# A change to a kernel

A Trainium2 kernel in raw Bass. Each change is traced through the code before it is run; then its result is given, and at the end why.

## The inputs

From the reference program:

~~~python
D_MODEL = 1024
BATCH = 1
SEQ = 512
DEPTH = 1
DEC_BATCH = 1
DEC_SEQ = 64
PAST_LEN = 512
CHUNK = 64
SSM_WIDTH = D_MODEL
SSM_GROUP = 16
SSM_GROUPS = SSM_WIDTH // SSM_GROUP
SSM_STATE = 64
N_HEADS = 16
HEAD_DIM = 64
N_KV_HEADS = 4
Q_PER_KV = N_HEADS // N_KV_HEADS
ATT_WIDTH = N_HEADS * HEAD_DIM
KV_WIDTH = N_KV_HEADS * HEAD_DIM
WINDOW = 128
WIN_CHUNKS = WINDOW // CHUNK
N_MEM = 256
X_HEADS = 4
X_HEAD_DIM = D_MODEL // X_HEADS
X_WIDTH = X_HEADS * X_HEAD_DIM
D_FF = 4 * D_MODEL
EPS = 1e-6
NEG_INF = -1e30
OFF_Q = SSM_WIDTH
OFF_K = OFF_Q + ATT_WIDTH
OFF_V = OFF_K + KV_WIDTH
OFF_GS = OFF_V + KV_WIDTH
OFF_GA = OFF_GS + D_MODEL
IN_WIDTH = OFF_GA + D_MODEL
kernel_name = "hybrid_s5_swa_streaming_step"
~~~

The reference program's inputs, by name, type and shape:

~~~text
x_prompt: float32 [1, 512, 1024]
x_sample: float32 [1, 64, 1024]
mem_prompt: float32 [1, 256, 1024]
cache_win_k: float32 [1, 1, 128, 4, 64]
cache_win_v: float32 [1, 1, 128, 4, 64]
state_ssm_re: float32 [1, 1, 64, 64]
state_ssm_im: float32 [1, 1, 64, 64]
cache_mem_k: float32 [1, 1, 256, 4, 256]
cache_mem_v: float32 [1, 1, 256, 4, 256]
norm_mix_pre: float32 [1, 1024]
norm_mix_post: float32 [1, 1024]
w_in: float32 [1, 1024, 4608]
ssm_a_re: float32 [1, 64, 64]
ssm_a_im: float32 [1, 64, 64]
ssm_log_dt: float32 [1, 64]
ssm_b_re: float32 [1, 64, 64, 16]
ssm_b_im: float32 [1, 64, 64, 16]
ssm_c_re: float32 [1, 64, 16, 64]
ssm_c_im: float32 [1, 64, 16, 64]
ssm_d: float32 [1, 1024]
w_glu: float32 [1, 1024, 1024]
attn_sinks: float32 [1, 16]
p_ssm: float32 [1, 1024, 1024]
p_att: float32 [1, 1024, 1024]
w_out: float32 [1, 1024, 1024]
norm_x_pre: float32 [1, 1024]
norm_x_post: float32 [1, 1024]
norm_mem: float32 [1, 1024]
w_xq: float32 [1, 1024, 1024]
w_xk: float32 [1, 1024, 1024]
w_xv: float32 [1, 1024, 1024]
w_xo: float32 [1, 1024, 1024]
norm_ff_pre: float32 [1, 1024]
norm_ff_post: float32 [1, 1024]
w_ff1: float32 [1, 1024, 4096]
w_ff2: float32 [1, 4096, 1024]
~~~

## The kernel

This version passes the check below. Parts that the changes do not touch are left out, as marked.

~~~python
import math
from contextlib import ExitStack
import concourse.bass as bass
from concourse import mybir
F32 = mybir.dt.float32
F32R = mybir.dt.float32r
I32 = mybir.dt.int32
ACT = mybir.ActivationFunctionType
ALU = mybir.AluOpType
AX = mybir.AxisListType
P = 128
D = 1024
KT = D // P
TP, TS = 512, 64
TT = TP + TS
HT = TT // 2
EPS = 1e-6
NMEM = 256
CH = 64
NKV, HD = 4, 64
KV = NKV * HD
PAIRS = 32
SB = 4
NB = TT // SB
NBP = TP // SB
PB = 4
MAGIC = 1.5 * 2.0 ** 23
TWO_PI = 2 * math.pi
# ... lines 29 to 31 left out
T_Z, T_PATT, T_GLU, T_PSSM, T_WOUT = 0, 36, 44, 52, 60
T_XK, T_XV, T_XQ, T_XO, T_FF = 68, 76, 84, 92, 100
QUARTERS = 4
T_END = T_FF + 16 * QUARTERS
AHEAD = 3
SSM_SLABS = {m: list(range(12 + 3 * m, 15 + 3 * m)) for m in range(8)}
G_MIX_PRE, G_MIX_POST, G_X_PRE, G_X_POST, G_MEM, G_FF_PRE, G_FF_POST, G_D = range(8)
VEC_ROWS = ("norm_mix_pre", "norm_mix_post", "norm_x_pre", "norm_x_post", "norm_mem", "norm_ff_pre", "norm_ff_post",
            "ssm_d")
class Chain:
    def __init__(self, eng, sem):
        self.eng, self.sem, self.base, self.k, self.i, self.per = eng, sem, 0, 0, None, 0
    def __call__(self, ins):
        self.k += 1
        ins.then_inc(self.sem, 1)
        self.eng.wait_ge(self.sem, self.base + self.k + (0 if self.i is None else self.i * self.per))
    def enter(self, i, first, per):
        self.base += self.k - first * per
        self.k, self.i, self.per, self.first = 0, i, per, first
    def leave(self, end):
        assert self.k == self.per, (self.k, self.per)
        self.base += end * self.per
        self.k, self.i = 0, None
def build(nc, a):
    ds = bass.ds
    ctx = ExitStack()
    with ctx:
        def at(off, name, shape, dt=F32):
            with ExitStack() as s:
                if off:
                    s.enter_context(nc.sbuf_tensor(f"below_{name}", [P, off // 4], F32))
                return s.enter_context(nc.sbuf_tensor(name, shape, dt))
# ... lines 64 to 112 left out
        def nxt(name, shape, dt=F32):
            n = 4
            for s in shape[1:]:
                n *= s
            r = at(off[0], name, shape, dt)
            off[0] += (n + 31) // 32 * 32
            return r
# ... lines 120 to 196 left out
        gp = ctx.enter_context(nc.psum_tensor("gp", [P, 4, 512], F32))
        sp_ = ctx.enter_context(nc.psum_tensor("sp", [P, 4, 512], F32))
        x_copy = nc.dram_tensor("x_scratch", (P, KT * TT), F32).ap()
        gates = nc.dram_tensor("gates_scratch", (16, P, TT), F32).ap()
        def att_slab(k):
            return q4[:, k // 2, :, (k % 2) * CH:(k % 2 + 1) * CH]
# ... lines 203 to 205 left out
        def by_time(ap):
            return ap.rearrange("p (s c) -> p c s", s=SB)
        def sem(name):
            return ctx.enter_context(nc.semaphore(name))
# ... lines 210 to 340 left out
        UNITS = ("h", 0, 1, 2, 3)
# ... lines 342 to 344 left out
        PAIR = {"g0": gp[:, 0:2], "g1": gp[:, 2:4], "s": sp_[:, 2:4]}
        X_TILES = {(0, 4): 0, (1, 2): 1, (1, 5): 2, (2, 2): 3, (2, 5): "h"}
        def o_tile(u, c):
            return oh[:, c, :] if u == "h" else oT[:, u, 512 * c:512 * c + 512]
        def s_tile(u):
            return s1h[:] if u == "h" else s1[:, u, :]
        row_ps = [sp_[:, 0:2], sp_[:, 2:4], gp[:, 2:4], sp_[:, 0:2], sp_[:, 2:4]]
        IN_X0, IN_ATT, IN_Y, IN_Y2, IN_MIX, IN_X1, IN_X2, IN_FF = (8 * n for n in range(8))
        N_RAW = 16
        ACT_BEFORE = {T_Z: 0, T_PATT: 36, T_GLU: 36, T_PSSM: 44, T_WOUT: 44, T_XK: 52, T_XQ: 68}
        DVE_BEFORE = {T_Z: 0, T_PATT: 0, T_GLU: 8, T_PSSM: 8, T_WOUT: 16, T_XK: 16, T_XQ: 16, T_XO: 24, T_FF: 32}
        TG = 96
        NTG = TT // TG
        ADDS = {1: 0, 2: 7, 3: 14, 5: 21}
        XD = {1: 0, 3: 8, 5: 16}
        SUM_BANK = {1: 0, 2: 0, 3: 2, 4: 2, 5: 2}
        SQUARES = {1: 0, 2: 8, 3: 16, 4: 24, 5: 32}
        block = ctx.enter_context(nc.Block())
        @block.sync
        def _(sp):
            def load_w(t, s, src):
                if not isinstance(t, int) or t >= 2:
                    sp.wait_ge(wl_done, t - 1)
                sp.dma_start(wraw[s][:], src).then_inc(w_loaded[s], 16)
# ... lines 369 to 396 left out
            for t0, name in ((T_PATT, "p_att"), (T_GLU, "w_glu"), (T_PSSM, "p_ssm"), (T_WOUT, "w_out"), (T_XK, "w_xk"),
                             (T_XV, "w_xv"), (T_XQ, "w_xq"), (T_XO, "w_xo")):
                for j in range(8):
                    load_w(t0 + j, j % 2, w_of[name][:, :, j * P:(j + 1) * P])
                    if t0 == T_PATT and j >= 3:
                        load_gate = j - 3
                        if load_gate == 0:
# ... lines 404 to 410 left out
                        sp.dma_start(gate[:, load_gate % 2], gates[8 + load_gate]).then_inc(gate_loaded[load_gate % 2], 16)
                    if t0 == T_GLU and j < 7:
                        n = 5 + j
                        sp.wait_ge(gsig_ready, n - 1)
                        sp.dma_start(gate[:, n % 2], gates[8 + n if n < 8 else n - 8]).then_inc(gate_loaded[n % 2], 16)
                    if (t0 == T_PSSM and j >= 6) or (t0 == T_WOUT and j < 2):
                        n = (6 + j if t0 == T_PSSM else 14 + j)
                        sp.wait_ge(gsig_ready, n - 1)
                        sp.dma_start(gate[:, n % 2], gates[n - 8]).then_inc(gate_loaded[n % 2], 16)
                    if t0 == T_WOUT and j in (0, 3):
                        i = j // 3
                        if i == 1:
                            sp.wait_ge(memr_used, 1)
                        sp.dma_start(memr[:], a["mem_prompt"][0, i * P:(i + 1) * P, :]).then_inc(mem_loaded[i], 16)
                    if t0 == T_XO and j == 5:
                        sp.wait_ge(gemm_done, T_XO + 1)
                        sp.dma_start(gff[:], a["norm_ff_post"][0].partition_broadcast(P)).then_inc(gff_loaded, 16)
                    if t0 == T_XK and j == 4:
                        sp.wait_ge(gemm_done, T_XK)
                        sp.dma_start(smk[:], a["cache_mem_k"][0, 0].rearrange("(m p) h d -> p m (h d)", p=P)).then_inc(smk_loaded, 16)
# ... lines 431 to 450 left out
        def _(pool):
# ... lines 452 to 463 left out
            def bk(ap, shape):
                return ap.unsqueeze(len(ap.shape)).broadcast_to(shape)
            def phase_args(m):
                sh = [P, PB, NB]
                th = bk(thl[:, 0, ds(PB * m, PB)], sh)
                tl = bk(thl[:, 1, ds(PB * m, PB)], sh)
                ci = cidx[:].unsqueeze(1).broadcast_to(sh)
                e0 = earg[:, 0].rearrange("p (j c) -> p j c", j=PB)
                e1 = earg[:, 1].rearrange("p (j c) -> p j c", j=PB)
                g.tensor_tensor(e1, ci, tl, ALU.mult)
                seq(g.tensor_tensor(e0, ci, th, ALU.mult))
                pool.wait_ge(turns_ready, m + 1)
                seq(g.tensor_tensor(e0, e0, turns[:], ALU.subtract))
                g.tensor_tensor(e0, e0, e1, ALU.add).then_inc(earg_ready, 1)
# ... lines 478 to 509 left out
            def e_table(m):
                if m >= 2:
                    pool.wait_ge(h_ready, m - 1)
                pool.wait_ge(trig_ready, m + 1)
                e0 = earg[:, 0].rearrange("p (j c) -> p j c", j=PB)
                e1 = earg[:, 1].rearrange("p (j c) -> p j c", j=PB)
                g.tensor_tensor(ei[m % 2][:], e0, e1, ALU.mult).then_inc(e_ready, 1)
                pool.wait_ge(e_ready, m + 1)
# ... lines 518 to 547 left out
            def add_square(n, k):
                pool.wait_ge(sq_ready, SQUARES[n] + k + 1)
                g.tensor_tensor(acc[:], acc[:], sq[:, k % 2], ALU.add).then_inc(sq_used, 1)
                pool.wait_ge(sq_used, ADDS[n] + k)
            def add_x(first, k):
                pool.wait_ge(x_part, first + k + 1)
                g.tensor_tensor(x[:, k, :], x[:, k, :], raw[:, k % 2, :], ALU.add).then_inc(x_done, 1)
# ... lines 555 to 566 left out
            def gain(u, c):
                if c == 0:
                    pool.wait_ge(ssq_ready, u + 1)
                else:
                    pool.wait_ge(ff2_evac, 37 + u)
                g.tensor_tensor(o_tile(u, c), o_tile(u, 0) if c == 0 else s_tile(u), gff[:, 512 * c:512 * c + 512], ALU.mult) \
                 .then_inc(gained, 1)
            pool.wait_ge(gff_loaded, 16)
            for c in range(2):
                for u in range(4):
                    gain(u, c)
                    if c and u == 2:
                        pool.wait_ge(th_ready, 1)
                        y = oh[0:TS].rearrange("p c x -> p (c x)")
                        g.tensor_tensor(y, y, xT[0:TS, 4, :], ALU.add).then_inc(yh_ready, 1)
        @block.scalar
        def _(act):
            seq = Chain(act, act_seq)
            s_ = nc.scalar
            def split_h(t, j):
                w, s = j % 2, j % 4
                act.wait_ge(w_loaded[w], 8 * (t - w) + 16)
                if not isinstance(t, int) or t >= 4:
                    act.wait_ge(gemm_done, t - 3)
                s_.activation(wH[s][:], wraw[w][:], ACT.Copy).then_inc(wh_done, 1)
            def result(j):
                return gp[:, 2 * (j % 2):2 * (j % 2) + 2, 0:HT]
            def halves(ap):
                return ap.rearrange("p (h c) -> p h c", h=2)
# ... lines 596 to 600 left out
            def row_root(i):
                n = tok[i][1]
                act.wait_ge(x_loaded[i], 16)
                seq(s_.activation(xsq[i][0:n, :], xin[0:n, i, :], ACT.Square, accum_out=xss[0:n, 0, i:i + 1]))
                s_.activation(xss[0:n, 1, i:i + 1], xss[0:n, 0, i:i + 1], ACT.Sqrt, bias=eps[0:n, 0:1], scale=1.0 / D) \
                  .then_inc(xr_ready, 1)
            def row_h(i):
                t0, n = tok[i]
                act.wait_ge(xnt_ps, i + 1)
                last = s_.activation(aH[:, :, t0:t0 + n].rearrange("p (b k) q -> p b k q", b=2),
                                     row_ps[i].rearrange("p b (k q) -> p b k q", k=4)[:, :, :, 0:n], ACT.Copy)
                last.then_inc(xh_done, 1) if i < 4 else last.then_inc(in_h, KT)
# ... lines 613 to 624 left out
            def square(n, src, k):
                if k == 0:
                    if n > 1:
                        act.wait_ge(sum_ps, n - 1)
                    s_.activation(acc[:], src, ACT.Square).then_inc(sq_ready, 1)
                else:
                    if k > 2:
                        act.wait_ge(sq_used, ADDS[n] + k - 2)
                    s_.activation(sq[:, k % 2], src, ACT.Square).then_inc(sq_ready, 1)
            def square_for_pe(src, k):
                if k >= 2:
                    act.wait_ge(x4_used, k - 1)
                s_.activation(sq[:, k % 2], src, ACT.Square).then_inc(sq_ready, 1)
            def root(n):
                act.wait_ge(sum_ps, n)
                s_.activation(rms[0:TG, 0, 0:NTG], sp_[0:TG, SUM_BANK[n], HT:HT + NTG], ACT.Sqrt, bias=eps[0:TG, 0:1], scale=1.0 / D) \
                  .then_inc(root_ready, 1)
            def keep_rstd(n, i):
                act.wait_ge(rstd_ps, n)
                s_.activation(halves(rs[:]), sp_[:, 0:2, 0:HT], ACT.Copy).then_inc(rs_ready, 1)
            def cut_x(gain, k):
                s_.activation(aH[:, k, :], x[:, k, :], ACT.Copy, scale=gains[:, 8 * gain + k:8 * gain + k + 1]).then_inc(in_h, 1)
            n_raw = [0]
            def cut_h(dst, src):
                n_raw[0] += 1
                act.wait_ge(raw_ready, n_raw[0])
                s_.activation(dst, src, ACT.Copy).then_inc(in_h, 1)
# ... lines 652 to 668 left out
            def whole_turns(m):
                act.wait_ge(earg_ready, m) if m else act.wait_ge(thl_ready, 1)
                for j in range(PB):
                    last = s_.activation(turns[:, j, :], cidx[:], ACT.Identity, bias=magic[:, 0:1],
                                         scale=thl[:, 0, PB * m + j:PB * m + j + 1])
                seq(last)
                s_.activation(turns[:], turns[:], ACT.Identity, bias=magic[:, 1:2]).then_inc(turns_ready, 1)
            def trig(m):
                act.wait_ge(earg_ready, m + 1)
                if m >= 2:
                    act.wait_ge(h_ready, m - 1)
                for j in range(PB):
                    s_.activation(rho[m % 2][:, j, :], cmask[:], ACT.Copy, scale=thl[:, 2, PB * m + j:PB * m + j + 1])
                seq(s_.activation(earg[:, 1], earg[:, 0], ACT.Abs))
                s_.activation(er[m % 2][:].rearrange("p j c -> p (j c)"), earg[:, 1], ACT.Sin, scale=-TWO_PI, bias=halfpi[:, 0:1])
                s_.activation(earg[:, 1], earg[:, 1], ACT.Sin, scale=-math.pi, bias=halfpi[:, 0:1])
                s_.activation(earg[:, 0], earg[:, 0], ACT.Sin, scale=math.pi).then_inc(trig_ready, 1)
# ... lines 686 to 722 left out
            def xt_copy(m):
                act.wait_ge(tab_ps, m + 1)
                s_.activation(xt[:].rearrange("p c (a s) q -> p (c a) (s q)", a=2), sp_[:, :, 0:2 * P], ACT.Copy).then_inc(xtab_cp, 1)
                if m >= 2:
                    act.wait_ge(y_ps, m - 1)
                s_.activation(toep[m % 2][:].rearrange("p (b c) -> p b c", b=2), sp_[:, 0:2, T0:T0 + 64], ACT.Copy).then_inc(toep_cp, 1)
            def evac_gate(t, j, n):
                act.wait_ge(gemm_done, t + 1)
                if not isinstance(n, int) or n >= 2:
                    act.wait_ge(gate_stored[j % 2], 8 * (n - j % 2))
                s_.activation(halves(sq[:, j % 2]), result(j), ACT.Copy).then_inc(evac_act, 1)
                act.wait_ge(evac_act, t + 1)
                act.dma_start(gates[ds(n, 1)].rearrange("o p c -> p (o c)"), sq[:, j % 2]).then_inc(gate_stored[j % 2], 16)
            def z_out(t):
                if t < 20:
                    evac_z(t, t)
                else:
                    evac_gate(t, t, t - 20)
            def ssm_step(m):
                for i, t in enumerate(SSM_SLABS[m]):
                    split_h(t + AHEAD, t + AHEAD)
                    z_out(t)
                    if i == 0 and m < 6:
                        whole_turns(m + 2)
                    if i == 1 and m < 7:
                        xt_copy(m + 1)
                if m < 6:
                    trig(m + 2)
# ... lines 751 to 777 left out
            def soften(n, b, c0, half):
                if half == 0:
                    act.wait_ge(m_ready, n + 1)
                for i in range(4 * half, 4 * half + 4):
                    last = s_.activation(sc[b][:, i, c0:192], sc[b][:, i, c0:192], ACT.Exp, bias=negm[:, b, i:i + 1],
                                         accum_out=den[:, b, i:i + 1])
                if half:
                    last.then_inc(p_ready, 1)
                    s_.activation(esink[:, b, :], esink[:, b, :], ACT.Exp).then_inc(es_ready, 1)
            def band_step(n, b, wide=True, c0=0):
                for h in range(2):
                    if wide:
                        act.wait_ge(pt_ps, 2 * n + h + 1)
                        s_.activation(pta[b][:, 4 * h:4 * h + 4, :],
                                      sp_[:, 0, :].rearrange("p (i c) -> p i c", i=4), ACT.Copy).then_inc(pta_cp, 1)
                    if c0 is not None:
                        soften(n + 1, 1 - b, c0, h)
                act.wait_ge(inv_ps, n + 1)
                if not isinstance(n, int) or n:
                    act.wait_ge(att_done, n)
                s_.activation(inv[:].rearrange("p r c -> p (r c)"), sp_[:, 3, :], ACT.Copy).then_inc(inv_cp, 1)
# ... lines 799 to 822 left out
            def gate_sig(n):
                act.wait_ge(gate_loaded[n % 2], 16 * (n // 2 + 1))
                if n >= 2:
                    act.wait_ge(evac_dve, n - 1)
                s_.activation(gsig[:, n % 2], gate[:, n % 2], ACT.Sigmoid).then_inc(gsig_ready, 1)
# ... lines 828 to 850 left out
            def mem_norm(i):
                act.wait_ge(mem_loaded[i], 16)
                if i == 1:
                    act.wait_ge(mm_ps, 1)
                seq(s_.activation(memn[:], memr[:], ACT.Square, accum_out=memss[:, i:i + 1]))
                s_.activation(memss[:, 2 + i:3 + i], memss[:, i:i + 1], ACT.Sqrt, bias=eps[:, 0:1], scale=1.0 / D) \
                  .then_inc(mn_ready, 1)
            def mem_cut(i):
                act.wait_ge(mm_ps, i + 1)
                for k in range(KT):
                    last = s_.activation(mmH[:, k, i * P:(i + 1) * P], sp_[:, 2 + k // 4, (k % 4) * P:(k % 4 + 1) * P],
                                         ACT.Copy, scale=gains[:, 8 * G_MEM + k:8 * G_MEM + k + 1])
                last.then_inc(mmh_done, 1)
# ... lines 864 to 875 left out
            def evac_mem(t, j):
                act.wait_ge(gemm_done, t + 1)
                if t >= T_XV + 2:
                    act.wait_ge(kvt_ps, t - T_XK - 1)
                dst = mkT[:, j, :] if t < T_XV else mvT[:, j % 2, :]
                s_.activation(dst, gp[:, 2 * (j % 2), 0:NMEM], ACT.Copy).then_inc(evac_act, 1)
# ... lines 882 to 902 left out
            def cross_soft(i):
                n = tok[i][1]
                act.wait_ge(xm_ready, i + 1)
                if i >= 2:
                    act.wait_ge(xpt_ps, 2 * i - 2)
                for h in range(4):
                    last = s_.activation(pc[i % 2][0:n, h, :], gp[0:n, 2 * (i % 2) + h // 2, (h % 2) * NMEM:(h % 2 + 1) * NMEM],
                                         ACT.Exp, bias=negm[0:n, i % 2, h:h + 1], scale=1.0 / 16,
                                         accum_out=den[0:n, i % 2, h:h + 1])
                last.then_inc(xp_ready, 1)
# ... lines 913 to 942 left out
            def square_unit(u, c):
                if u == "h":
                    act.wait_ge(fold_ps, c + 1)
                    return s_.activation(dump[0:TS, 5 * c + 4, :], sp_[0:TS, 2 + c, :], ACT.Square, accum_out=tst[0:TS, c, 4:5])
                act.wait_ge(ff2_evac, 32 + 5 * c + u)
                return s_.activation(dump[:, 5 * c + u, :], o_tile(u, 0) if c == 0 else s_tile(u), ACT.Square,
                                     accum_out=tst[:, c, u:u + 1])
            def root_unit(i, n):
                s_.activation(tst[0:n, 3, i:i + 1], tst[0:n, 1, i:i + 1], ACT.Sqrt, bias=tst[0:n, 2, i:i + 1], scale=1.0 / D) \
                  .then_inc(root5_ready, 1)
            def x_copy_tok(u, n):
                act.wait_ge(xtok_ps, n + 1)
                if u == "h":
                    s_.activation(xT[0:TS, 4, :].rearrange("p (b c) -> p b c", b=2), sp_[0:TS, 0:2, :], ACT.Copy).then_inc(xtok_cp, 1)
                else:
                    s_.activation(xT[:, u, :].rearrange("p (b c) -> p b c", b=2), sp_[:, 0:2, :], ACT.Copy).then_inc(xtok_cp, 1)
# ... lines 959 to 987 left out
        def _(dve):
            seq = Chain(dve, dve_seq)
            v = nc.vector
            def split_l(t, j):
                w, s = j % 2, j % 4
                dve.wait_ge(wh_done, t + 1)
                v.tensor_tensor(wL[s][:], wraw[w][:], wH[s][:], ALU.subtract).then_inc(wl_done, 1)
            def result(j):
                return gp[:, 2 * (j % 2):2 * (j % 2) + 2, 0:HT]
            def halves(ap):
                return ap.rearrange("p (h c) -> p h c", h=2)
            n_in = [0]
            def cut_l(dst, src, h):
                n_in[0] += 1
                dve.wait_ge(in_h, n_in[0])
                v.tensor_tensor(dst, src, h, ALU.subtract).then_inc(in_l, 1)
# ... lines 1004 to 1008 left out
            def row_scale(i):
                n = tok[i][1]
                dve.wait_ge(xr_ready, i + 1)
                seq(v.reciprocal(xss[0:n, 2, i:i + 1], xss[0:n, 1, i:i + 1]))
                if i >= 2:
                    dve.wait_ge(xnt_ps, i - 1)
                if i == 0:
                    dve.wait_ge(gmix_loaded, 16)
                v.scalar_tensor_tensor(xn[0:n, i % 2], xin[0:n, i], xss[0:n, 2, i:i + 1], gmix[0:n], ALU.mult, ALU.mult) \
                 .then_inc(xnt_ready, 1)
            def row_l(i):
                t0, n = tok[i]
                dve.wait_ge(xh_done, i + 1) if i < 4 else dve.wait_ge(in_h, KT)
                c = slice(t0, t0 + n)
                last = v.tensor_tensor(aL[:, :, c].rearrange("p (b k) q -> p b k q", b=2),
                                       row_ps[i].rearrange("p b (k q) -> p b k q", k=4)[:, :, :, 0:n],
                                       aH[:, :, c].rearrange("p (b k) q -> p b k q", b=2), ALU.subtract)
                last.then_inc(xl_done, 1) if i < 4 else last.then_inc(in_l, KT)
# ... lines 1027 to 1042 left out
            def inverse(n):
                dve.wait_ge(root_ready, n)
                v.reciprocal(rms[0:TG, 1, 0:NTG], rms[0:TG, 0, 0:NTG]).then_inc(rinv_ready, 1)
            def scaled(n, gain, k):
                return v.scalar_tensor_tensor(halves(raw[:, k % 2, :]), halves(o[:, k, :]),
                                              gains[:, 8 * gain + k:8 * gain + k + 1], sp_[:, 0:2, 0:HT], ALU.mult, ALU.mult)
            def cut_x(gain, k):
                n_in[0] += 1
                dve.wait_ge(in_h, n_in[0])
                v.scalar_tensor_tensor(aL[:, k, :], x[:, k, :], gains[:, 8 * gain + k:8 * gain + k + 1], aH[:, k, :],
                                       ALU.mult, ALU.subtract).then_inc(in_l, 1)
            def post_norm(n, gain):
                inverse(n)
                dve.wait_ge(rstd_ps, n)
                for k in range(KT):
                    seq(scaled(n, gain, k))
                    v.tensor_tensor(x[:, k, :], x[:, k, :], raw[:, k % 2, :], ALU.add).then_inc(x_done, 1)
            def post_norm_with_pool(n, gain, pre, between=None):
                inverse(n)
                dve.wait_ge(rstd_ps, n)
                for k in range(KT):
                    if k >= 2:
                        dve.wait_ge(x_done, XD[n] + k - 1)
                    scaled(n, gain, k).then_inc(x_part, 1)
                    if between:
                        between(k)
                    if k:
                        cut_x(pre, k - 1)
                cut_x(pre, KT - 1)
            def d(i):
                return dz[:, i]
            def tt(out, x0, x1, op):
                seq(v.tensor_tensor(out, x0, x1, op))
# ... lines 1076 to 1145 left out
            def b4(ap, m):
                return ap[:, ds(PB * m, PB)].unsqueeze(2)
# ... lines 1148 to 1182 left out
            def y_out(m):
                dve.wait_ge(y_ps, m + 1)
                u = z[:, m, :].rearrange("p (s c) -> p s c", s=SB)
                v.scalar_tensor_tensor(u, u, gains[:, 8 * G_D + m:8 * G_D + m + 1], y_slot, ALU.mult, ALU.add).then_inc(y_evac, 1)
            def ssm_step(m):
                t0 = SSM_SLABS[m][0] + AHEAD
                turn_in(m)
                split_l(t0, t0)
                scan_and_turn(m)
                split_l(t0 + 1, t0 + 1)
                split_l(t0 + 2, t0 + 2)
# ... lines 1194 to 1275 left out
            def mem_scale(i):
                dve.wait_ge(mn_ready, i + 1)
                seq(v.reciprocal(memss[:, 4 + i:5 + i], memss[:, 2 + i:3 + i]))
                v.tensor_scalar(memn[:], memr[:], memss[:, 4 + i:5 + i], None, ALU.mult).then_inc(memr_used, 1)
            def mem_cut(i):
                dve.wait_ge(mmh_done, i + 1)
                for k in range(KT):
                    c = slice(i * P, (i + 1) * P)
                    last = v.scalar_tensor_tensor(mmL[:, k, c], sp_[:, 2 + k // 4, (k % 4) * P:(k % 4 + 1) * P],
                                                  gains[:, 8 * G_MEM + k:8 * G_MEM + k + 1], mmH[:, k, c],
                                                  ALU.mult, ALU.subtract)
                last.then_inc(mml_done, 1)
# ... lines 1288 to 1293 left out
            def kv_out(i):
                dve.wait_ge(kvt_ps, i + 1)
                dst = mk if i < 8 else mv
                v.tensor_copy(dst[:, :, (i % 8) * P:(i % 8 + 1) * P],
                              sp_[:, 2 + i % 2, 0:2 * P].rearrange("p (m c) -> p m c", m=2)).then_inc(kvt_cp, 1)
            split_l(T_XK + 3, 3)
            def beside_post(k):
                split_l(T_XK + k + 1 + AHEAD, k + 1 + AHEAD)
                if k:
                    kv_out(k - 1)
# ... lines 1304 to 1317 left out
            def cross_max(i):
                n = tok[i][1]
                dve.wait_ge(xs_ps, i + 1)
                if i:
                    dve.wait_ge(xm_ready, i)
                if i >= 2:
                    dve.wait_ge(xp_ready, i - 1)
                ps = gp[0:n, 2 * (i % 2):2 * (i % 2) + 2, :].rearrange("p b (h c) -> p b h c", h=2)
                seq(v.reduce_max(mxw[0:n, 0:4].rearrange("p (b h) -> p b h", b=2), ps, axis=AX.X))
                v.tensor_scalar(negm[0:n, i % 2, 0:4], mxw[0:n, 0:4], -1.0 / 16, None, ALU.mult).then_inc(xm_ready, 1)
            def cross_norm(i):
                n = tok[i][1]
                dve.wait_ge(xp_ready, i + 1)
                seq(v.reciprocal(rden[0:n, i % 2, 0:4], den[0:n, i % 2, 0:4]))
                p = pc[i % 2][0:n]
                v.tensor_tensor(p, p, rden[0:n, i % 2, 0:4].unsqueeze(2).broadcast_to([n, 4, NMEM]), ALU.mult) \
                 .then_inc(xn_ready, 1)
# ... lines 1335 to 1356 left out
            def pair(q, j):
                return PAIR[FF1_PAIR[q][j]][:, :, 0:HT]
            def evac_unit(q, c, n):
                u = UNITS[n]
                if n < 4:
                    dve.wait_ge(unit_ps, 8 * q + 4 * c + n + 1)
                else:
                    dve.wait_ge(gemm_done, T_FF + 16 * q + 8 + 4 * c + 4)
                dst = s_tile(u) if q == 3 and c == 1 else o_tile(u, c)
                if q == 0:
                    v.tensor_copy(dst, FF2_BANK[c][u]).then_inc(ff2_evac, 1)
                else:
                    v.tensor_tensor(dst, o_tile(u, c), FF2_BANK[c][u], ALU.add).then_inc(ff2_evac, 1)
            def finish_unit(u, roots):
                dve.wait_ge(root5_ready, roots)
                if u == "h":
                    seq(v.reciprocal(tst[0:TS, 4, 4:5], tst[0:TS, 3, 4:5]))
                    v.scalar_tensor_tensor(oh[0:TS], sp_[0:TS, 2:4, :], tst[0:TS, 4, 4:5],
                                           gff[0:TS].rearrange("p (c x) -> p c x", c=2), ALU.mult, ALU.mult).then_inc(th_ready, 1)
                else:
                    seq(v.reciprocal(tst[:, 4, u:u + 1], tst[:, 3, u:u + 1]))
                    dve.wait_ge(gained, 5 + u)
                    v.scalar_tensor_tensor(oT[:, u, :], oT[:, u, :], tst[:, 4, u:u + 1], xT[:, u, :], ALU.mult, ALU.add) \
                     .then_inc(y_ready, 1)
# ... lines 1381 to 1383 left out
            for q in range(QUARTERS):
# ... lines 1385 to 1395 left out
                for j in range(8):
                    t = T_FF + 8 + 16 * q + j
                    if q < QUARTERS - 1 or j + AHEAD < 8:
                        split_l(t + AHEAD, j + AHEAD)
                    if j == 3 or (j == 7 and q < QUARTERS - 1):
                        for n in range(5):
                            evac_unit(q, j // 4, n)
# ... lines 1403 to 1416 left out
        def _(pe):
            mm = nc.tensor.matmul
            tr = nc.tensor.transpose
            def gemm(t, j, xh, xl, free, ready=None, cols=((0, HT), (HT, HT)), middle=None):
# ... lines 1421 to 1424 left out
                for k in range(KT):
                    if middle and k == KT // 2:
                        middle()
                    if ready is not None:
                        pe.wait_ge(in_l, ready + k + 1)
                    for w, y in ((wH[s], xh), (wH[s], xl), (wL[s], xh)):
                        for h, (c0, n) in enumerate(cols):
                            last = mm(gp[:, b + h, 0:n], w[:, k, :], y[:, k, c0:c0 + n],
                                      start=(k == 0 and w is wH[s] and y is xh),
                                      stop=(k == KT - 1 and w is wL[s]))
                last.then_inc(gemm_done, 1)
            def first_slabs(h):
                for t in range(2):
# ... lines 1438 to 1440 left out
                    for k in range(KT):
                        if h == 0 and k == 4:
                            turn_rows(3 + t)
                        for w, y in ((wH[t], aH), (wH[t], aL), (wL[t], aH)):
                            last = mm(gp[:, 2 * h + t, 0:n], w[:, k, :], y[:, k, c0:c0 + n],
                                      start=(k == 0 and w is wH[t] and y is aH), stop=(k == KT - 1 and w is wL[t]))
                    if h:
                        last.then_inc(gemm_done, 1)
            def turn_rows(i):
                t0, n = tok[i]
                pe.wait_ge(xnt_ready, i + 1)
                if i >= 3:
                    pe.wait_ge(xl_done, i - 2)
                for k in range(KT):
                    last = tr(row_ps[i][:, k // 4, (k % 4) * P:(k % 4) * P + n], xn[0:n, i % 2, k * P:(k + 1) * P],
                              ident[0:n, 0:n])
                last.then_inc(xnt_ps, 1)
# ... lines 1458 to 1464 left out
            def sums(n):
                pe.wait_ge(sq_used, ADDS[n] + KT - 1)
                for i in range(NTG):
                    last = mm(sp_[0:TG, SUM_BANK[n], HT + i:HT + i + 1], acc[:, i * TG:(i + 1) * TG], ones[:, 0:1], start=True, stop=True)
                last.then_inc(sum_ps, 1)
            def sum_on_pe(n, k):
                pe.wait_ge(sq_ready, SQUARES[n] + k + 1)
                for i in range(NTG):
                    last = mm(sp_[0:TG, SUM_BANK[n], HT + i:HT + i + 1], sq[:, k % 2, i * TG:(i + 1) * TG], ones[:, 0:1],
                              start=(k == 0 and i == 0), stop=(k == KT - 1 and i == NTG - 1), skip_group_check=True)
                last.then_inc(x4_used, 1) if k < KT - 1 else last.then_inc(sum_ps, 1)
            def spread(n):
                pe.wait_ge(rinv_ready, n)
                for i in range(NTG):
                    last = mm(sp_[:, i // 3, (i % 3) * TG:(i % 3 + 1) * TG], rms[0:TG, 1, i:i + 1].broadcast_to([TG, P]),
                              ident[0:TG, 0:TG], start=True, stop=True)
                last.then_inc(rstd_ps, 1)
            def z_slab(t, j, ready=None):
                free = (evac_act, 2 if t == 2 else t - 1)
                gemm(t, j, aH, aL, free, ready, ((0, 256), (256, 320)) if isinstance(t, int) and 8 <= t < 16 else ((0, HT), (HT, HT)))
            for t in range(8):
                if t >= 2:
# ... lines 1487 to 1540 left out
            def inputs(m):
                pe.wait_ge(xtab_cp, m + 1)
                pe.wait_ge(toep_cp, m + 1)
                pe.wait_ge(evac_act, 8)
                for c in range(2):
                    for q in range(SB):
                        for j in range(PB):
                            r = slice(32 * j, 32 * j + 32)
                            last = mm(sp_[:, j, c * NB:(c + 1) * NB], xt[r, c, q, :], z[r, m, q * NB:(q + 1) * NB],
                                      start=(q == 0), stop=(q == SB - 1), tile_position=(32 * j, 0))
                last.then_inc(v_ps, 1)
# ... lines 1552 to 1556 left out
                def y(q, j):
                    return sp_[32 * j:32 * j + 32, q, Y0:Y0 + NB]
# ... lines 1559 to 1576 left out
            def band_scores(n, b, c0, keys):
                pe.wait_ge(kx_ready, 4 if n == 8 else 2)
                if n >= 1:
                    pe.wait_ge(s_read, n)
                for kv in range(4):
                    for par in range(2):
                        r = slice(64 * par, 64 * par + 64)
                        i = 4 * par + kv
                        last = mm(gp[:, i // 2, (i % 2) * 192 + c0:(i % 2) * 192 + 192],
                                  q4[r, kv, n], keys(kv, par)[r], start=True, stop=True)
                last.then_inc(s_ps, 1)
            def k_keys(n, c0):
                c = slice(CH * n - 2 * CH + c0, CH * n + CH)
                return lambda kv, par: (z[:, 16 + kv // 2, c] if kv % 2 == par else kx[:, kv // 2, c])
            def sample_keys(kv, par):
                return (ks if kv % 2 == par else ksx)[:, kv // 2, :]
            def ssm_step(m):
                a, b, c = SSM_SLABS[m]
                z_slab(a, a)
                if m:
                    outputs(m - 1)
                z_slab(b, b)
                if m < 7:
                    table(m + 1)
                z_slab(c, c)
                if m < 7:
                    inputs(m + 1)
# ... lines 1604 to 1606 left out
            for i in range(9):
                if i % 2 == 0 and i >= 8:
                    pe.wait_ge(va_cp, i // 2 - 3)
                n = P if i < 8 else TS
# ... lines 1611 to 1627 left out
            def spread_inverse(n, b):
                pe.wait_ge(rden_ready, n + 1)
                if n >= 1:
                    pe.wait_ge(att_done, n)
                for kv in range(4):
                    for par in range(2):
                        i = 4 * par + kv
                        last = mm(sp_[64 * par:64 * par + 64, 3, kv * P:(kv + 1) * P], rden[:, b, i:i + 1].broadcast_to([P, HD]),
                                  ident[:], start=True, stop=True, tile_position=(0, 64 * par))
                last.then_inc(inv_ps, 1)
            def band_step(n, b, wide, narrow, v_wide, v_narrow, scores):
                pe.wait_ge(p_ready, n + 1)
                if narrow and n >= 2:
                    pe.wait_ge(ptb_cp, n - 1)
                for h in range(2):
                    if h and scores:
                        scores()
                    if wide and (n > 1 or h):
                        pe.wait_ge(pta_cp, 2 * n - 2 + h)
                    for kv in (2 * h, 2 * h + 1):
# ... lines 1648 to 1660 left out
                for piece in (("wide",) if wide else ()) + (("narrow",) if narrow else ()):
# ... lines 1662 to 1664 left out
                        pe.wait_ge(ptb_cp, max(n, 1))
                    for kv in range(4):
                        c = slice(kv * HD, (kv + 1) * HD)
                        for par in range(2):
                            dst = sp_[64 * par:64 * par + 64, 2, kv * P:(kv + 1) * P]
                            st = dict(start=(kv == 0 and (piece == "wide" or not wide)),
                                      stop=(kv == 3 and (piece == "narrow" or not narrow)), skip_group_check=True)
                            if piece == "wide":
                                last = mm(dst, v_wide(c), pta[b][:, 2 * kv + par, :], tile_position=(0, 64 * par), **st)
                            else:
                                r = slice(64 * par, 64 * par + 64)
                                last = mm(dst, v_narrow(c, par), ptb[b][r, kv, :], tile_position=(64 * par, 64 * par), **st)
                last.then_inc(o_ps, 1)
            def v_pair(n):
                return lambda c: vp[:, n, c]
            def v_one(n):
                return lambda c, par: vp[64:128, n - 1 if n else 8, c] if par else vp[0:64, n, c]
            band_scores(1, 1, 64, k_keys(1, 64))
            pe.wait_ge(y_evac, 9)
            for w in range(2):
                for c in range(2):
                    last = tr(sp_[0:PAIRS, w, c * P:(c + 1) * P], fin[:, c, :, w], ident[:])
            last.then_inc(va_ps, 1)
            pe.wait_ge(va_cp, 7)
            band_step(0, 0, False, True, None, v_one(0), lambda: band_scores(2, 0, 0, k_keys(2, 0)))
            band_step(1, 1, True, False, v_pair(0), None, lambda: band_scores(3, 1, 0, k_keys(3, 0)))
            for n in range(2, 6):
                band_step(n, n % 2, True, True, v_pair(n - 2), v_one(n),
                          lambda: band_scores(n + 2, n % 2, 0, k_keys(n + 2, 0)))
            band_step(6, 0, True, True, v_pair(4), v_one(6), lambda: band_scores(8, 0, 0, sample_keys))
            band_step(7, 1, True, True, v_pair(5), v_one(7), None)
            band_step(8, 0, True, True, lambda c: cv[:, c], v_one(8), None)
            for j in range(8):
                free = (s_read, 9) if j < 2 else (evac_dve, j - 1)
                gemm(T_PATT + j, j, aH, aL, free, IN_ATT if j == 0 else None)
            for j in range(8):
                free = (evac_dve, 8 + j - 1) if j < 2 else (evac_act, ACT_BEFORE[T_GLU] + j - 1)
                gemm(T_GLU + j, j, bH, bL, free, IN_Y if j == 0 else None)
            for j in range(8):
                free = (evac_act, ACT_BEFORE[T_PSSM] + j - 1) if j < 2 else (evac_dve, 8 + j - 1)
                gemm(T_PSSM + j, j, aH, aL, free, IN_Y2 if j == 0 else None)
            def mem_turn(i):
                pe.wait_ge(memr_used, i + 1)
                if i:
                    pe.wait_ge(mml_done, i)
                for k in range(KT):
                    last = tr(sp_[:, 2 + k // 4, (k % 4) * P:(k % 4 + 1) * P], memn[:, k * P:(k + 1) * P], ident[:])
                last.then_inc(mm_ps, 1)
            for j in range(8):
                free = (evac_dve, 16 + j - 1) if j < 2 else (evac_act, ACT_BEFORE[T_WOUT] + j - 1)
                gemm(T_WOUT + j, j, bH, bL, free, IN_MIX if j == 0 else None)
                if j in (1, 4):
                    mem_turn(j // 3)
            def kv_turn(i):
                pe.wait_ge(evac_act, ACT_BEFORE[T_XK] + i + 1)
                if i >= 2:
                    pe.wait_ge(kvt_cp, i - 1)
                src = mkT[:, i, :] if i < 8 else mvT[:, i % 2, :]
                for m in range(2):
                    last = tr(sp_[:, 2 + i % 2, m * P:(m + 1) * P], src[:, m * P:(m + 1) * P], ident[:])
                last.then_inc(kvt_ps, 1)
            pe.wait_ge(mml_done, 2)
            for j in range(16):
                gemm(T_XK + j, j, mmH, mmL, (evac_act, ACT_BEFORE[T_XK] + j - 1), None, ((0, NMEM),),
                     (lambda: kv_turn(j - 1)) if j else None)
                if j in (0, 12):
                    sums(1 if j == 0 else 2)
                if j in (1, 13):
                    spread(1 if j == 1 else 2)
            kv_turn(15)
            pe.wait_ge(smk_loaded, 16)
            for i in range(4):
                if i < 2:
                    pe.wait_ge(kvt_cp, 15 + i)
                else:
                    pe.wait_ge(smk_cp, i - 1)
                for k in range(2):
                    for m in range(2):
                        c = (2 * i + k) * P
                        last = tr(sp_[:, 2 + i % 2, (2 * k + m) * P:(2 * k + m + 1) * P], smk[:, m, c:c + P], ident[:])
                last.then_inc(smk_ps, 1)
            for j in range(8):
                free = (evac_act, ACT_BEFORE[T_XQ] + j - 1) if j < 2 else (evac_dve, DVE_BEFORE[T_XQ] + j - 1)
                gemm(T_XQ + j, j, aH, aL, free, IN_X1 if j == 0 else None)
            def cross_scores(i):
                t0, n = tok[i]
                keys = mkT if i < 4 else smkT
                if i < 2:
                    pe.wait_ge(evac_dve, DVE_BEFORE[T_XO])
                else:
                    pe.wait_ge(xp_ready, i - 1)
                for h in range(4):
                    for d in range(2):
                        last = mm(gp[0:n, 2 * (i % 2) + h // 2, (h % 2) * NMEM:(h % 2 + 1) * NMEM],
                                  xq[:, 2 * h + d, t0:t0 + n], keys[:, 2 * h + d, :], start=(d == 0), stop=(d == 1))
                last.then_inc(xs_ps, 1)
            def cross_mix(i):
                n = tok[i][1]
                vals = mv if i < 4 else smv
                pe.wait_ge(xn_ready, i + 1)
                for half in range(2):
                    if i:
                        pe.wait_ge(xpt_cp, 2 * i - 1 + half)
                    for h in range(2):
                        for m in range(2):
                            last = tr(sp_[:, half, (2 * h + m) * P:(2 * h + m) * P + n],
                                      pc[i % 2][0:n, 2 * half + h, m * P:(m + 1) * P], ident[0:n, 0:n])
                    last.then_inc(xpt_ps, 1)
                if i < 3:
                    cross_scores(i + 2)
                pe.wait_ge(xpt_cp, 2 * i + 2)
                if i:
                    pe.wait_ge(ca_l, i)
                for k in range(KT):
                    for m in range(2):
                        last = mm(sp_[:, 2 + k // 4, (k % 4) * P:(k % 4) * P + n], vals[:, m, k * P:(k + 1) * P],
                                  ptc[:, k // 2, m, 0:n], start=(m == 0), stop=(m == 1))
                last.then_inc(xo_ps, 1)
            pe.wait_ge(smk_cp, 4)
            pe.wait_ge(smv_loaded, 16)
            cross_scores(0)
            cross_scores(1)
            for i in range(5):
                cross_mix(i)
            pe.wait_ge(ca_l, 5)
            pe.wait_ge(xp_ready, 5)
            for j in range(8):
                free = None if j < 2 else (evac_dve, DVE_BEFORE[T_XO] + j - 1)
                gemm(T_XO + j, j, aH, aL, free)
            sums(3)
            spread(3)
            EV = DVE_BEFORE[T_FF]
            def parts(q, j, ks):
                t = T_FF + 16 * q + j
                s, d = j % 4, PAIR[FF1_PAIR[q][j]]
                for k in ks:
                    for w, y in ((wH[s], aH), (wH[s], aL), (wL[s], aH)):
                        for h in range(2):
                            last = mm(d[:, h, 0:HT], w[:, k, :], y[:, k, h * HT:(h + 1) * HT],
                                      start=(k == 0 and w is wH[s] and y is aH),
                                      stop=(k == KT - 1 and w is wL[s]))
                if ks[-1] == KT - 1:
                    last.then_inc(gemm_done, 1)
            def begin(q, j):
                pe.wait_ge(wl_done, T_FF + 16 * q + j + 1)
                p = FF1_PAIR[q][j]
                before = [i for i in range(j) if FF1_PAIR[q][i] == p]
                if before:
                    pe.wait_ge(evac_dve, EV + 8 * q + before[-1] + 1)
                elif q == 0:
                    pe.wait_ge(evac_dve, EV)
                else:
                    pe.wait_ge(ff2_evac, 10 * (q - 1) + {"s": 5, "g0": 7, "g1": 9}[p])
            def turn_x(u, n):
                pe.wait_ge(rs_ready, 2)
                if n:
                    pe.wait_ge(xtok_cp, n)
                t0, n = (TP, TS) if u == "h" else (u * P, P)
                for k in range(KT):
                    last = tr(sp_[0:n, k // 4, (k % 4) * P:(k % 4 + 1) * P], x[:, k, t0:t0 + n], ident[:])
                last.then_inc(xtok_ps, 1)
            def ff1(q):
                for j in range(2):
                    begin(q, j)
                for k in range(KT):
                    if q == 0:
                        pe.wait_ge(in_l, IN_X2 + k + 1)
                    for j in range(2):
                        parts(q, j, [k])
                    if q == 0:
                        sum_on_pe(4, k)
                if q == 0:
                    spread(4)
                for j in range(2, 8):
                    if (q, j) in X_TILES:
                        if q:
                            pe.wait_ge(ff2_evac, 10 * q)
                        turn_x(X_TILES[q, j], list(X_TILES).index((q, j)))
                    begin(q, j)
                    parts(q, j, range(KT))
            def fold_rows(c):
                pe.wait_ge(fold_ready, 1)
                pe.wait_ge(ff2_evac, 35 if c == 0 else 36)
                mm(sp_[0:TS, 2 + c, :], fold[:, 0:TS], oh[:, 0, :] if c == 0 else s1h[:], start=True, stop=True).then_inc(fold_ps, 1)
            def ff2(q, c):
                if c == 0:
                    pe.wait_ge(evac_dve, EV + 8 * q + 7)
                    if q:
                        pe.wait_ge(ff2_evac, 10 * q)
                    pe.wait_ge(xtok_cp, (1, 3, 5, 5)[q])
                else:
                    pe.wait_ge(evac_dve, EV + 8 * q + 8)
                    pe.wait_ge(ff2_evac, 10 * q + 2)
                for i in range(4):
                    t = T_FF + 16 * q + 8 + 4 * c + i
                    s = (4 * c + i) % 4
                    pe.wait_ge(wl_done, t + 1)
                    order = [(kk, n) for kk in range(2) for n in range(5)] if i < 3 else [(kk, n) for n in range(5) for kk in range(2)]
                    for kk, n in order:
                        k, u = 2 * i + kk, UNITS[n]
                        if q == 3 and (c, i, n, kk) in ((1, 0, 0, 1), (1, 3, 4, 0)):
                            fold_rows(c if i else 0)
                        if c == 0 and (n == 0 or i == 3):
                            pe.wait_ge(in_l, IN_FF + 8 * q + k + 1)
                        if u == "h":
                            passes = [(fH[:, k, TP:TT + TS], w) for w in (wH[s], wL[s])]
                        else:
                            c0 = slice(u * P, (u + 1) * P)
                            passes = [(fH[:, k, c0], wH[s]), (fH[:, k, c0], wL[s]), (fL[:, k, c0], wH[s])]
                        for m, (y, w) in enumerate(passes):
                            wk = w[:].rearrange("p k c -> p (k c)")[:, 512 * kk:512 * kk + 512]
                            last = mm(FF2_BANK[c][u], y, wk, start=(k == 0 and m == 0), stop=(k == KT - 1 and m == len(passes) - 1))
                        if k == KT - 1:
                            if n < 4:
                                last.then_inc(unit_ps, 1)
                    last.then_inc(gemm_done, 1)
            for q in range(QUARTERS):
                ff1(q)
                for c in range(2):
                    ff2(q, c)
_INS = ["x_prompt", "x_sample", "mem_prompt", "cache_win_k", "cache_win_v", "state_ssm_re", "state_ssm_im",
        "cache_mem_k", "cache_mem_v", "norm_mix_pre", "norm_mix_post", "w_in", "ssm_a_re", "ssm_a_im", "ssm_log_dt",
        "ssm_b_re", "ssm_b_im", "ssm_c_re", "ssm_c_im", "ssm_d", "w_glu", "attn_sinks", "p_ssm", "p_att", "w_out",
        "norm_x_pre", "norm_x_post", "norm_mem", "w_xq", "w_xk", "w_xv", "w_xo", "norm_ff_pre", "norm_ff_post",
        "w_ff1", "w_ff2"]
_OUTS = [("y_prompt", (1, 512, 1024)), ("y_sample", (1, 64, 1024)), ("win_k_prompt", (1, 1, 128, 4, 64)),
         ("win_v_prompt", (1, 1, 128, 4, 64)), ("ssm_re_prompt", (1, 1, 64, 64)), ("ssm_im_prompt", (1, 1, 64, 64)),
         ("mem_k_prompt", (1, 1, 256, 4, 256)), ("mem_v_prompt", (1, 1, 256, 4, 256)),
         ("win_k_sample", (1, 1, 128, 4, 64)), ("win_v_sample", (1, 1, 128, 4, 64)),
         ("ssm_re_sample", (1, 1, 64, 64)), ("ssm_im_sample", (1, 1, 64, 64))]
def kernel(**inputs):
    import concourse.bacc as bacc
    import numpy as np
    from concourse.bass_utils import run_bass_kernel_spmd
    nc = bacc.Bacc("TRN2", target_bir_lowering=False, num_devices=1)
    arrays, aps = {}, {}
    for name in _INS:
        arr = np.ascontiguousarray(inputs[name])
        arrays[f"in_{name}"] = arr
        aps[name] = nc.dram_tensor(f"in_{name}", arr.shape, mybir.dt.from_np(arr.dtype), kind="ExternalInput").ap()
    for name, shape in _OUTS:
        aps[name] = nc.dram_tensor(f"out_{name}", shape, F32, kind="ExternalOutput").ap()
    build(nc, aps)
    r = run_bass_kernel_spmd(nc, [arrays], core_ids=[0])
    return tuple(r.results[0][f"out_{name}"] for name, _ in _OUTS)
~~~

## The check

Each version is built for the chip and then run in the instruction-level simulator with its race detector on. The run must end, and the outputs must be finite and agree with the reference within bounds. A version can fail by a data race, a semaphore race, a deadlock, NaN or inf, wrong values, a read of memory that it has not written, or a refusal by the build. The simulator fills memory that was never written with NaN and refuses most reads of bytes that still belong to an earlier tile. The race detector takes semaphore waits and drains, with what follows from them, as order. Queue order serves between TensorE's matmuls and transposes, except in the row-tile case below; on another engine it does not order a compute instruction's write after an earlier compute instruction's read, whatever the distance. It also counts as data races, when nothing orders them, two engines on one PSUM bank and 32-partition quadrant, reads included; two matmuls from different row tiles of one tiling mode into one bank and quadrant; and two Pool instructions in which different Q7 cores both read or both write the same 16 partitions, the cores being counted from each operand's start partition. A wait on an engine's compute instruction covers its earlier compute instructions. Most reads of SBUF or PSUM bytes last written under another tensor's name are refused, padding included.

## Change 1, to the kernel above

~~~diff
--- before.py
+++ after.py
@@ -1862,8 +1862,8 @@
                     order = [(kk, n) for kk in range(2) for n in range(5)] if i < 3 else [(kk, n) for n in range(5) for kk in range(2)]
                     for kk, n in order:
                         k, u = 2 * i + kk, UNITS[n]
-                        if q == 3 and (c, i, n, kk) in ((1, 0, 0, 1), (1, 3, 4, 0)):
-                            fold_rows(c if i else 0)
+                        if q == 3 and (c, i, n, kk) in ((1, 1, 0, 0), (1, 3, 4, 0)):
+                            fold_rows(0 if i == 1 else 1)
                         if c == 0 and (n == 0 or i == 3):
                             pe.wait_ge(in_l, IN_FF + 8 * q + k + 1)
                         if u == "h":
~~~

### Trace

1. The only hunk is in `ff2`. In quarter 3 the trigger `(1, 0, 0, 1)` becomes `(1, 1, 0, 0)`, and the argument `c if i else 0` becomes `0 if i == 1 else 1`. The places touched are the PE position of `fold_rows(0)`, its waits on `fold_ready` and `ff2_evac` 35, its write to `sp_[0:TS, 2, :]`, its reads of `fold` and `oh[:, 0, :]`, and the first increment of `fold_ps`.

2. Are there still exactly two calls, with the right arguments? For i < 3 the order is kk outer and n inner, so i=1 begins with (kk=0, n=0). The tuple (c=1, i=1, n=0, kk=0) is met once and gives `fold_rows(0)`. For i=3 the order is n outer, so (1,3,4,0) is met once and gives `fold_rows(1)`. The test has `q == 3` and c=1, so no other quarter or column half matches. Call 0 still precedes call 1, so `fold_ps` 1 still means bank 2 and `fold_ps` 2 still means bank 3, as `act.wait_ge(fold_ps, c + 1)` expects.

3. What now runs ahead of the fold? Before, PE issued i=0, kk=0, n=0..4 and then the fold. Now i=0, kk=1, n=0..4 and `last.then_inc(gemm_done, 1)` also come first, followed by `pe.wait_ge(wl_done, t + 1)` for i=1. That wait is the only new one in front of the fold.

4. Can that wait close a cycle? For q=3, c=1, i=1 the slab is index 5 of the second half. DVE runs `split_l(t + AHEAD, j + AHEAD)`, so slab 5 is split at j=2 and slab 6 at j=3; the five `evac_unit(3, 0, n)` follow at j=3. They raise `ff2_evac` from 30 to 35. The DVE queue is strict FIFO by the Trainium skill's VectorE queue description, so `ff2_evac` 35 cannot arrive before slab 5 is split. The fold needed 35 already, so the wait on slab 5 adds no dependence that was not there. ACT's `split_h` for slab 5 must also lie before any ACT wait on `fold_ps`, since DVE reaches 35 only through it.

5. Could slab 7 be caught behind ACT's wait on `fold_ps` 1? PE needs slab 7 only at i=3. Both the old and the new fold come before i=3, so the fold needs nothing from slab 7. No cycle opens here.

6. Did the 35 wait guard the kk=1 matmuls that have now slipped ahead of it? Those write `FF2_BANK[1][u]`, whose table is left out. The five c=1 units all receive their `start=True` write at kk=0, which preceded the old fold with only `pe.wait_ge(ff2_evac, 10 * q + 2)`, value 32. The kk=1 writes go to the same five banks, so they touch no bank that was not already overwritten before 35. Their operands come from `fH`, `fL` and the same slab, already gated by `evac_dve` and `wl_done`.

7. Is bank 2 of `sp_` free at the later point, or does c=1 accumulate there? `begin` lets `PAIR["s"]`, which is `sp_[:, 2:4]`, be overwritten after `10 * (q - 1) + 5` evacuations, when no c=1 unit need be evacuated. So c=1 sums do not live in banks 2 and 3. By the Trainium skill's PSUM page, `start=True` clears bits over its own 2 KiB bank and written quadrants only, so the open c=1 sums in other banks survive. The fold's own wait for 35 orders it after the c=0 evacuations.

8. Does anyone overwrite `oh[:, 0, :]` before the delayed read? `gain` on Pool takes u from 0 to 3, never "h". `finish_unit("h")` writes `oh[0:TS]` after `root5_ready`, and it reads `sp_[0:TS, 2:4, :]`, the results of both folds. The printed `square_unit("h", c)` waits on `fold_ps`. The Pool addition into `y` waits on `th_ready`, later still. The ACT root list that joins these is left out, but it was untouched, and `fold_ps` 1 and 2 still each follow the fold read they announce.

9. Does an early `gemm_done` release a reuse? The slab index 4 count now arrives before the fold. The printed reuse gate for the weight slabs, `split_h`, waits `t - 3`, and slab 7, the last, needs only slab 3. The final `unit_ps` and `gemm_done` counts, from i=3, still follow `fold_rows(0)`.

10. No fault is found. The riskiest access is the later write of `sp_[0:TS, 2, :]` amid open c=1 sums; `pe.wait_ge(ff2_evac, 35 if c == 0 else 36)` and the bank split shown by `begin` close it. The forecast is a pass.

Verdict before the run: it passes the check (chance of passing: 95 in 100).

### Result

The version passed the check. It also gave the right result on a Trainium2 chip.

## Why change 1 passed

A near version deadlocked:

~~~text
DeadlockException: Deadlock detected!
simulate(): machine quiescent with 53 timeline(s) still parked — deadlock:
  core 0 I-13637: parked on SemWait { wait: SyncWait { sync_type: semaphore, id: 226, ant_name: Some("ff2_evac"), wait_mode: sem_ge_imm, wait_value: Some(36), wait_reg: None }, receive_overhead_ns: 29 }
  core 0 I-136
~~~

From that version to this one:

~~~diff
--- before.py
+++ after.py
@@ -1864,5 +1864,5 @@
                         k, u = 2 * i + kk, UNITS[n]
                         if q == 3 and (c, i, n, kk) in ((1, 1, 0, 0), (1, 3, 4, 0)):
-                            fold_rows(c if i else 0)
+                            fold_rows(0 if i == 1 else 1)
                         if c == 0 and (n == 0 or i == 3):
                             pe.wait_ge(in_l, IN_FF + 8 * q + k + 1)
~~~

The easiest break was the argument of the moved call. `fold_rows(0 if i == 1 else 1)` gives 0 at (1, 1, 0, 0), so PE waits `ff2_evac` for 35: 30 from three quarters plus the five c=0 units of quarter 3. Those units are already computed, and DVE evacuates them at j=3, after splitting slab 5 at j=2. The wait for 36 stays at (1, 3, 4, 0).

The near version kept `c if i else 0`. At i=1, c is 1, so the first call became `fold_rows(1)` with the wait for 36. Evacuation 36 is unit "h" of c=1, for which DVE needs `unit_ps` 8·3 + 4·1 + 0 + 1 = 29. PE raises that only at `k == KT - 1`, in i=3, behind its own wait at i=1. The message's parked wait on `ff2_evac` with value 36 fits this; instruction I-13637 is likely that PE wait, though the message does not name its engine.

In the passing call at (1, 3, 4, 0), unit "h" (n=0) has already finished k=7 under the n-outer order, so 29 is posted before PE waits. The deciding rule comes from the code: PE must not wait for a count that depends on its own later matmuls.

The trace in hindsight. Step 2 decided it: it unrolled both trigger tuples and found arguments 0 then 1. Steps 4 and 5 closed the slab waits. The trace did not work out why 36 is reachable only at the second position: `unit_ps` 29 comes from unit "h" at k=7 in i=3. That is a gap, which the near version's message exposes. Steps 6 and 7 rested partly on the left-out `FF2_BANK` table, inferred from `begin`, and step 8 on the left-out ACT root list. The pass, with the right result on the chip, settles those doubts for this version.

To carry over. When a call with an argument-dependent semaphore wait moves to another loop trip, evaluate the argument there and check that the awaited count does not depend on matmuls that the same PE stream issues later.
